# A change to a kernel

A Trainium2 kernel in raw Bass. Each change is traced through the code before it is run; then its result is given, and at the end why.

## The inputs

From the reference program:

~~~python
D_MODEL = 1024
BATCH = 1
SEQ = 1024
DEPTH = 1
DEC_BATCH = 8
DEC_SEQ = 4
PAST_LEN = 256
PAGE_SIZE = 128
N_META = 16
ATT_WIDTH = D_MODEL // 2
POOL_WIDTH = D_MODEL - ATT_WIDTH
N_ATT_HEADS = 4
HEAD_DIM = ATT_WIDTH // N_ATT_HEADS
QK_DIM = HEAD_DIM // 2
ROPE_DIM = QK_DIM // 4
ROPE_THETA = 500000.0
POOL_WINDOWS = (2, 4, 8, 16)
N_POOL_GROUPS = len(POOL_WINDOWS)
POOL_GROUP_DIM = POOL_WIDTH // N_POOL_GROUPS
POOL_STATE = max(POOL_WINDOWS) - 1
IN_WIDTH = 3 * ATT_WIDTH + POOL_WIDTH
N_KEYS = 128
N_EXPERTS = N_KEYS * N_KEYS
PEER_HEADS = 8
PEER_QDIM = 256
PEER_HALF = PEER_QDIM // 2
PEER_TOPK = 16
PEER_BLOCK = 128
Q_BLOCK = 128
EPS = 1e-6
NEG = -1e30
kernel_name = 'hymba_diffattn_pool_peer_step'
_drawn_inputs = setup_inputs
def setup_inputs(seed: int = 0) -> dict:
    key = jax.random.key(seed)
    ks = jax.random.split(key, 26)
    f32 = jnp.float32
    n_pages = PAST_LEN // PAGE_SIZE
    n_pool = (DEC_BATCH * n_pages * 5) // 4
    nrm = lambda k, s, sc: jax.random.normal(k, s, f32) * sc
    gain = lambda k, s: 1.0 + 0.05 * jax.random.normal(k, s, f32)
    perm = jax.random.permutation(ks[5], n_pool)[:DEC_BATCH * n_pages]
    return {
        'x_prompt': nrm(ks[0], (BATCH, SEQ, D_MODEL), 1.0),
        'x_sample': nrm(ks[1], (DEC_BATCH, DEC_SEQ, D_MODEL), 1.0),
        'cache_k': nrm(ks[2], (DEPTH, n_pool, PAGE_SIZE, N_ATT_HEADS, 2 * QK_DIM), 1.0),
        'cache_v': nrm(ks[3], (DEPTH, n_pool, PAGE_SIZE, N_ATT_HEADS, HEAD_DIM), 1.0),
        'state_pool': nrm(ks[4], (DEPTH, DEC_BATCH, POOL_STATE, POOL_WIDTH), 1.0),
        'page_table': perm.reshape(DEC_BATCH, n_pages).astype(jnp.int32),
        'meta_tokens': nrm(ks[6], (N_META, D_MODEL), 1.0),
        'norm1_g': gain(ks[7], (DEPTH, D_MODEL)),
        'w_in': nrm(ks[8], (DEPTH, D_MODEL, IN_WIDTH), D_MODEL ** -0.5),
        'q_norm_g': gain(ks[9], (DEPTH, QK_DIM)),
        'k_norm_g': gain(ks[10], (DEPTH, QK_DIM)),
        'lambda_q1': nrm(ks[11], (DEPTH, QK_DIM), 0.1),
        'lambda_k1': nrm(ks[12], (DEPTH, QK_DIM), 0.1),
        'lambda_q2': nrm(ks[13], (DEPTH, QK_DIM), 0.1),
        'lambda_k2': nrm(ks[14], (DEPTH, QK_DIM), 0.1),
        'subln_g': gain(ks[15], (DEPTH, HEAD_DIM)),
        'w_pool': nrm(ks[16], (DEPTH, N_POOL_GROUPS, POOL_GROUP_DIM, POOL_GROUP_DIM), POOL_GROUP_DIM ** -0.5),
        'b_pool': nrm(ks[17], (DEPTH, N_POOL_GROUPS, POOL_GROUP_DIM), 0.02),
        'pool_scale': gain(ks[18], (DEPTH, POOL_WIDTH)),
        'w_out': nrm(ks[19], (DEPTH, D_MODEL, D_MODEL), D_MODEL ** -0.5),
        'norm2_g': gain(ks[20], (DEPTH, D_MODEL)),
        'w_query': nrm(ks[21], (DEPTH, D_MODEL, PEER_HEADS * PEER_QDIM), D_MODEL ** -0.5),
        'sub_keys': nrm(ks[22], (DEPTH, PEER_HEADS, 2, N_KEYS, PEER_HALF), PEER_HALF ** -0.5),
        'w_u': nrm(ks[23], (DEPTH, N_EXPERTS, D_MODEL), D_MODEL ** -0.5),
        'w_v': nrm(ks[24], (DEPTH, N_EXPERTS, D_MODEL), 0.3),
    }
def setup_inputs(seed=0):
    import zlib
    import numpy as np
    out = dict(_drawn_inputs(seed))
    spreads = {}
    factors = {'b_pool': 3.407}
    for name, (base, spread) in spreads.items():
        noise = np.random.default_rng([zlib.crc32(name.encode()), seed]).standard_normal(out[name].shape)
        drawn = base * np.exp(spread * noise) if base else spread * noise
        out[name] = __import__('jax').numpy.asarray(drawn.astype(out[name].dtype))
    for name, factor in factors.items():
        out[name] = (out[name] * factor).astype(out[name].dtype)
    return out
~~~

## The kernel

This version passes the check below. Parts that the changes do not touch are left out, as marked.

~~~python
import math
from contextlib import ExitStack
import concourse.bass as bass
from concourse import mybir
import numpy as np
F32 = mybir.dt.float32
BF16 = mybir.dt.bfloat16
I32 = mybir.dt.int32
U32 = mybir.dt.uint32
ALU = mybir.AluOpType
ACT = mybir.ActivationFunctionType
AX = mybir.AxisListType
P = 128
# ... lines 14 to 16 left out
HEADS = 4
QK = 64
ROPE = QK // 4
# ... lines 20 to 23 left out
SEQS = 8
NEW = 4
PAST = 256
PAGE = 128
PAGES = PAST // PAGE
TILES = 9
LAST = TILES - 1
TAIL = META + SEQ - LAST * P
ROWS8 = TAIL + SEQS * NEW
KEYS = LAST * P
KTW = KEYS + ROWS8
# ... lines 35 to 39 left out
GROUPS = 2 * PH
# ... lines 41 to 44 left out
LAM_INIT = 0.8 - 0.6 * math.exp(-0.3 * 0)
SLOTS = 5
GRP = 4
SW = PAST + ROWS8
FOLD = 64
ROWSF = FOLD + ROWS8
TOPU = 10
_SHORT = -PICKS % SLOTS
# ... lines 53 to 66 stand in the diff
    flip_x1 = (x1 + 1, x1 + 2)
    r2 = x1 + 2
    route = x1 + 3
    take = (route + DC, route + 2 * DC, route + 3 * DC, route + 4 * DC)
# ... lines 71 to 76 stand in the diff
class Counter:
    def __init__(self, eng):
        self.eng, self.count = eng, {}
    def __call__(self, sem, more=1):
# ... lines 81 to 83 left out
        for sem, n in self.count.items():
            self.eng.sem_inc(sem, -n)
        self.count = {}
def build(nc, x, xT, g1T, w_in, gqk, cs, mt, mst, state, w_pool, b_poolT, scaleT, wqT, skT, g2T, g2b, lams,
          rows01, w_out, subT, mask, mext, msam, ktc, vc, pages, wuv, iota,
          y_all, k_all, v_all, p_last, state_old):
    with ExitStack() as ctx:
# ... lines 91 to 94 left out
        def sem(name):
            return ctx.enter_context(nc.semaphore(name))
# ... lines 97 to 100 left out
        KT = sb("KT", HEADS * KTW)
# ... lines 102 to 108 left out
        ext = sb("ext", 2 * ROWS8 + P)
        emask = sb("emask", ROWS8)
        ident = sb("ident", P)
        fold_id = sb("fold_id", ROWS8)
# ... lines 113 to 117 left out
        dots = sb("dots", SLOTS)
        gel = sb("gel", SLOTS)
# ... lines 120 to 127 left out
        att = maskw
        w_route = big2[:, :].rearrange("p (c n) -> p c n", c=DC)
        KT3 = KT[:, :].rearrange("p (h n) -> p h n", h=HEADS)
# ... lines 131 to 148 left out
        e0, e1, aT, x1n = (work[:, a:a + 1024] for a in (0, 1024, 2048, 3072))
        scores = work[:, 0:2048].rearrange("p (g n) -> p g n", g=GROUPS)
# ... lines 151 to 153 left out
        qT = qpw[:, 0:512].rearrange("p (h n) -> p h n", h=HEADS)
        pyT = qpw[:, 512:1024].rearrange("p (g n) -> p g n", g=HEADS)
# ... lines 156 to 162 left out
        ex0, ex1, exT = ext[:, 0:ROWS8], ext[:, ROWS8:2 * ROWS8], ext[:, 2 * ROWS8:]
# ... lines 164 to 188 left out
        Y = pb("Y", 1024)
        S0 = pb("S0", 1024)
        S1 = pb("S1", 1024)
        T = pb("T", 512)
        O = pb("O", 512)
        S = [S0, S1]
# ... lines 195 to 199 left out
        pe_own, act_own, dve_own, pool_own = sem("pe_own"), sem("act_own"), sem("dve_own"), sem("pool_own")
        c_w_in = [sem(f"c_w_in{c}") for c in range(DC)]
        c_act = sem("c_act")
        c_dve = sem("c_dve")
# ... lines 204 to 242 left out
        x1n_free = sem("x1n_free")
        mask_in = sem("mask_in")
# ... lines 245 to 247 left out
        s_ready = sem("s_ready")
        nm_ready, exp_ready = sem("nm_ready"), sem("exp_ready")
        a_ready, a_used = sem("a_ready"), sem("a_used")
        t_free, t_ready = sem("t_free"), sem("t_ready")
# ... lines 252 to 272 left out
        dot_ready = sem("dot_ready")
        diag_ready = sem("diag_ready")
        y_ready = sem("y_ready")
        y_free = sem("y_free")
# ... lines 277 to 283 stand in the diff
        @block.sync
        def _(sp):
            n = Counter(sp)
# ... lines 287 to 306 left out
            for c in range(DC):
                sp.dma_start(w_in_sb[:, c, :], w_in[c]).then_inc(c_w_in[c], 16)
                if c == 1:
                    sp.dma_start(hgqk, gqk).then_inc(c_dve, 16)
                    sp.dma_start(bpT, b_poolT).then_inc(c_dve, 16)
                    sp.dma_start(scT, scaleT).then_inc(c_dve, 16)
# ... lines 313 to 318 stand in the diff
                    sp.dma_start(hwp, w_pool).then_inc(c_pe, 16)
                    sp.dma_start(hst[0:SEQS * STATE, :], state).then_inc(c_pe, 16)
                    sp.dma_start(hmst[0:SEQS * STATE, :], mst).then_inc(c_pe, 16)
# ... lines 322 to 327 left out
            with sp.Fori(0, LAST // 2) as j:
# ... lines 329 to 333 left out
            head_store(LAST, 0)
# ... lines 335 to 338 left out
            sp.wait_ge(folded, n(folded))
            sp.dma_start(w_out_sb, w_out.rearrange("(c p) n -> p c n", p=P)).then_inc(wo_in, 16)
            def a_load(t):
# ... lines 342 to 349 stand in the diff
                for g in range(SEQS // GRP):
                    sp.dma_start(msam_sb[g], msam[g]).then_inc(sam_in, 16)
                sp.dma_start(sam_q.rearrange("p h n -> p (h n)"), qp_dram[LAST][:, 0:512]).then_inc(sam_in, 16)
                for i in range(2 * SEQS):
                    g, what, b = i // (2 * GRP), (ktc, vc)[i // GRP % 2], i % GRP
                    sp.wait_ge(kv_free, n(kv_free))
                    for j in range(PAGES):
                        at = (GRP * g + b) * PAGES + j
                        page = sp.value_load(pt[0:1, at:at + 1], min_val=0, max_val=ktc.shape[0] - 1)
# ... lines 359 to 363 left out
            def y_out(t):
                r = tile_rows(t)
                sp.wait_ge(y_store, n(y_store))
                sp.dma_start(y_all[t][0:r, :], (aT if r == P else e0)[0:r, :]).then_inc(stored, 16)
# ... lines 368 to 380 stand in the diff
            y_out(LAST)
        @block.gpsimd
        def _(pool):
            n = Counter(pool)
            pool.memset(ident[:, :], 0.0).then_inc(pool_own, 1)
            pool.memset(hp[1], 0.0).then_inc(p0_ready, 1)
            pool.wait_ge(pool_own, n(pool_own))
            pool.affine_select(out=ident[:, :], in_=ident[:, :], compare_op=ALU.not_equal, fill=1.0,
# ... lines 389 to 392 left out
            for base in (0, -FOLD):
                pool.affine_select(out=fold_id[:, :], in_=fold_id[:, :], compare_op=ALU.not_equal, fill=1.0,
                                   base=base, pattern=[[-1, ROWS8]], channel_multiplier=1).then_inc(pool_own, 1)
# ... lines 396 to 400 left out
            def head(par):
                pool.wait_ge(xT_in[par], n(xT_in[par], 16))
                v = hxT[par].rearrange("p (c n) -> p c n", c=DC)
                pool.tensor_tensor(v, v, hg1.unsqueeze(2).to_broadcast([P, DC, P]), ALU.mult).then_inc(pool_own, 1)
                pool.wait_ge(pool_own, n(pool_own))
                pool.sem_inc(xg_ready, 1)
            with pool.Fori(0, LAST // 2):
                head(0)
                head(1)
                n.settle()
            head(0)
            pool.sem_inc(head_over, 1)
            n.settle()
            def gather(r, steps):
                for k in range(steps):
# ... lines 416 to 419 left out
                    pool.wait_ge(slot_free[SLOT[k]], n(slot_free[SLOT[k]]))
                    pool.indirect_dma_start(ring[SLOT[k]][0:r, :], None, wuv,
                                            bass.IndirectOffsetOnAxis(ap=idx_c[0:r, k:k + 1], axis=0)
                                            ).then_inc(landed[SLOT[k]], 16)
                n.settle()
            with pool.Fori(0, LAST):
# ... lines 426 to 428 left out
        def _(pe):
            n = Counter(pe)
            def head(par, first=False, last=False):
                pe.wait_ge(xg_ready, n(xg_ready))
                for q in range(4):
                    pe.wait_ge(z_free, n(z_free))
                    for c in range(DC):
                        if first and q == 0:
                            pe.wait_ge(c_w_in[c], n(c_w_in[c], 16))
                        mm = pe.matmul(zbank[q], hxT[par][:, c * P:(c + 1) * P],
                                       w_in_sb[:, c, q * 512:(q + 1) * 512], start=(c == 0), stop=(c == DC - 1))
                    mm.then_inc(z_ready, 1)
                pe.wait_ge(qk_ready, n(qk_ready))
                pe.wait_ge(qTp_free, n(qTp_free))
                for h in range(HEADS):
                    mm = pe.transpose(qTp[:, h * P:(h + 1) * P], hqk[par][:, h * P:(h + 1) * P], ident[:, :])
                mm.then_inc(qTp_ready, 1)
                pe.wait_ge(kTp_free, n(kTp_free))
                for h in range(HEADS):
                    mm = pe.transpose(kTp[:, h * P:(h + 1) * P], hqk[par][:, 512 + h * P:512 + (h + 1) * P], ident[:, :])
                mm.then_inc(kTp_ready, 1)
                pe.wait_ge(p_ready, n(p_ready))
                pe.wait_ge(mt_in[par], n(mt_in[par], 16))
                for g in range(4):
                    s = slice(g * P, (g + 1) * P)
                    pe.matmul(dTp[:, s], hp[par][:, s], hmt[par][:, s], start=True, stop=False)
                    mm = pe.matmul(dTp[:, s], hp[1 - par][:, s], hmt[par][:, 512 + g * P:512 + (g + 1) * P],
                                   start=False, stop=not last)
                    if last:
                        r = SEQS * STATE
                        mm = pe.matmul(dTp[:, s], hst[0:r, s], hmst[0:r, s], start=False, stop=True)
                mm.then_inc(dTp_ready, 1)
                pe.wait_ge(dT_ready, n(dT_ready))
                pe.wait_ge(py_free, n(py_free))
                for g in range(4):
                    s = slice(g * P, (g + 1) * P)
                    mm = pe.matmul(pyp[:, s], hwp[:, s], hdT[:, s], start=True, stop=True)
                mm.then_inc(py_ready, 1)
                pe.wait_ge(pe_done, n(pe_done))
                pe.sem_inc(in_free, 1)
# ... lines 469 to 471 left out
            head(0, first=True)
            head(1)
            n.settle()
            with pe.Fori(1, LAST // 2):
                head(0)
                head(1)
                n.settle()
            head(0, last=True)
# ... lines 480 to 482 left out
            for j in range(GROUPS):
# ... lines 484 to 486 left out
                bank = S[j % 2]
                for c in range(DC):
                    mm = pe.matmul(bank[:, c * P:(c + 1) * P], wqT_sb[:, j, c * P:(c + 1) * P], skT_sb[:, j, :],
                                   start=True, stop=True)
                mm.then_inc(fold_ready, 1)
# ... lines 492 to 495 left out
            def scores_of(h, u, last):
                c, m = divmod(u, 2)
                r = slice(QK * c, QK * c + QK)
                if h == 0 and u == 0:
                    pe.wait_ge(qp_in, n(qp_in, 16))
                if u == 0:
                    pe.wait_ge(s_free, n(s_free))
                    if last:
                        pe.wait_ge(t_free, n(t_free))
                mm = pe.matmul(S[c][:, m * 512:(m + 1) * 512], qT[r, h, :], KT3[r, h, m * 512:(m + 1) * 512],
                               start=True, stop=True)
                if last and m == 1:
                    mm = pe.matmul(T[:, c * ROWS8:(c + 1) * ROWS8], qT[r, h, :], KT3[r, h, KEYS:KTW],
                                   start=True, stop=True)
                    if c == 0:
                        mm.then_inc(pe_own, 1)
                        pe.wait_ge(pe_own, n(pe_own))
                if m == 1 and last and c == 1:
                    mm.then_inc(s_ready, 2)
# ... lines 515 to 520 stand in the diff
                for i in range(4):
# ... lines 522 to 530 stand in the diff
                    pe.sem_inc(a_used, 1)
                    if h == 0:
                        pe.wait_ge(o_free, n(o_free))
                for b in (2 * u, 2 * u + 1):
                    mm = pe.matmul(O[:, h * P:(h + 1) * P], aT[:, b * P:(b + 1) * P], V3[:, b, h * P:(h + 1) * P],
                                   start=(b == 0), stop=(b == LAST - 1) and not last, skip_group_check=True)
                if u == 3 and last:
                    mm = pe.matmul(O[:, h * P:(h + 1) * P], exT[0:ROWS8, :], V3[0:ROWS8, LAST, h * P:(h + 1) * P],
                                   start=False, stop=True, skip_group_check=True)
                if u == 3 and h == HEADS - 1:
                    mm.then_inc(o_ready, 1)
            def sample_scores(b):
# ... lines 543 to 545 left out
                for h in range(HEADS):
                    lo = P + P * h - (bl * 32 + h * 8)
                    w = QZ[:, lo:lo + P]
                    a, z = (bl == 0 and h == 0), (bl == GRP - 1 and h == HEADS - 1)
                    for i in range(PAGES):
                        pe.matmul(sam_s[:, i * P:(i + 1) * P], w, sam_kv[b % 2][:, (i * HEADS + h) * P:(i * HEADS + h + 1) * P],
                                  start=a and i == 0, stop=z, skip_group_check=True)
                    mm = pe.matmul(sam_s[:, PAST:SW], w, KT3[:, h, KEYS:KTW], start=False, stop=z,
                                   skip_group_check=True)
                mm.then_inc(qz_free, 1)
            def sample_flip():
                pe.wait_ge(sam_a, n(sam_a))
                pe.wait_ge(t_free, n(t_free))
                pe.transpose(T[:, 0:P], Ps[:, 0:P], ident[:, :])
                pe.transpose(T[:, P:2 * P], Ps[:, P:2 * P], ident[:, :])
                pe.transpose(T[0:ROWS8, 2 * P:3 * P], Ps[:, 2 * P:SW], ident[:, :]).then_inc(t_ready, 1)
            def sample_values(b):
                pe.wait_ge(qz_ready, n(qz_ready))
                pe.wait_ge(kv_in[b % 2], n(kv_in[b % 2], 32))
                for h in range(HEADS):
                    z = b == SEQS - 1
                    for i in range(PAGES + 1):
                        lo = P + P * (HEADS * i + h) - (TAIL + NEW * b)
                        if i < PAGES:
                            w, v = AZ[:, lo:lo + P], sam_kv[b % 2][:, i * 512 + h * P:i * 512 + (h + 1) * P]
                        else:
                            w, v = AZ[0:ROWS8, lo:lo + P], V3[0:ROWS8, LAST, h * P:(h + 1) * P]
                        mm = pe.matmul(sam_y[:, h * P:(h + 1) * P], w, v, start=(b == 0 and h == 0 and i == 0),
                                       stop=z and i == PAGES, skip_group_check=True)
                mm.then_inc(qz_free, 1)
            def flip_att():
                pe.wait_ge(att_ready, n(att_ready))
                pe.wait_ge(t_free, n(t_free))
                for h in range(HEADS):
                    mm = pe.transpose(T[:, h * P:(h + 1) * P], att[:, h * P:(h + 1) * P], ident[:, :])
                mm.then_inc(t_ready, 1)
            def project(u):
# ... lines 583 to 586 left out
                lhs = aT[:, c * P:(c + 1) * P] if c < HEADS else pyT[:, c - HEADS, :]
                mm = pe.matmul(S0[:, m * 512:(m + 1) * 512], lhs, w_out_sb[:, c, m * 512:(m + 1) * 512],
                               start=(c == 0), stop=(c == DC - 1), skip_group_check=True)
                if u == 2 * DC - 1:
                    mm.then_inc(proj_ready, 1)
            def flip_x1(m):
                if m == 0:
                    pe.wait_ge(x1_ready, n(x1_ready))
                pe.wait_ge(t_free, n(t_free))
                for i in range(4):
                    b = 4 * m + i
                    mm = pe.transpose(T[:, i * P:(i + 1) * P], x1n[:, b * P:(b + 1) * P], ident[:, :])
                mm.then_inc(t_ready, 1)
            def route(u):
# ... lines 601 to 604 left out
                mm = pe.matmul(route_bank[q], aT[:, c * P:(c + 1) * P], w_route[:, c, q * 512:(q + 1) * 512],
                               start=(c == 0), stop=(c == DC - 1), skip_group_check=True)
                if c == DC - 1:
                    mm.then_inc(route_ready, 1)
            def a_part(k, last=False, samples=False):
                at = Plan
                for h in range(HEADS):
                    for u in at.head(k, at.scores, h):
                        scores_of(h, u, last)
                    for m in at.head(k, at.flip, h):
                        flip(m, last)
                    for u in at.head(k, at.values, h):
                        values(h, u, last)
                if samples:
                    for g in range(SEQS // GRP):
                        s = at.sample0 + at.samplew * g
# ... lines 621 to 627 left out
                if k == at.flip_att:
                    flip_att()
                if at.project <= k < at.project + 2 * DC:
                    project(k - at.project)
                for m in range(2):
                    if k == at.flip_x1[m]:
                        flip_x1(m)
# ... lines 635 to 655 stand in the diff
            with pe.Fori(0, LAST - 1):
                for k in range(PICKS):
                    g_step(k, P, PICKS)
# ... lines 659 to 666 left out
        def _(act):
# ... lines 668 to 670 left out
            act.sem_inc(t_free, 1)
# ... lines 672 to 674 left out
            def head(par, t):
                act.wait_ge(x_in[par], n(x_in[par], 16))
                act.activation(hx[par], hx[par], ACT.Square, accum_out=ss1).then_inc(act_own, 1)
                act.wait_ge(act_own, n(act_own))
                act.activation(rs1, ss1, ACT.Sqrt, scale=1.0 / D, bias=eps).then_inc(sq_ready, 1)
                act.wait_ge(r1_ready, n(r1_ready))
                act.wait_ge(qk_free, n(qk_free))
                for q in range(4):
                    act.wait_ge(z_ready, n(z_ready))
                    dst = [hqk[par][:, 0:512], hqk[par][:, 512:1024], V3[:, t, :], hp[par]][q]
                    act.activation(dst, zbank[q], ACT.Copy, scale=rs1).then_inc(act_own, 1)
                    act.wait_ge(act_own, n(act_own))
                    act.sem_inc(z_free, 1)
                    if q == 1:
                        act.sem_inc(qk_raw, 1)
                    if q == 2:
                        act.wait_ge(ss16_ready, n(ss16_ready))
                        act.activation(rs16, ss16, ACT.Sqrt, scale=1.0 / QK, bias=eps).then_inc(rs16_ready, 1)
                act.sem_inc(p_ready, 1)
                act.sem_inc(v_store, 1)
                act.wait_ge(qTp_ready, n(qTp_ready))
                act.activation(hqp[par][:, 0:512], qTp, ACT.Copy).then_inc(act_own, 1)
                act.wait_ge(act_own, n(act_own))
                act.sem_inc(qTp_free, 1)
                act.sem_inc(qp_store, 1)
                act.wait_ge(dTp_ready, n(dTp_ready))
                act.activation(hdT, dTp, ACT.Copy).then_inc(dT_ready, 1)
            with act.Fori(0, LAST // 2) as j:
                head(0, 2 * j)
                head(1, 2 * j + 1)
                n.settle()
            head(0, LAST)
# ... lines 707 to 712 left out
            def exps(c, last):
                act.wait_ge(nm_ready, n(nm_ready))
                act.activation([e0, e1][c], [e0, e1][c], ACT.Exp, scale=-1.0, bias=nm[:, c:c + 1],
                               accum_out=sums[:, c:c + 1]).then_inc(act_own, 1)
                if last:
                    act.activation([ex0, ex1][c], [ex0, ex1][c], ACT.Exp, scale=-1.0, bias=nm[:, c:c + 1],
                                   accum_out=sums[:, 2 + c:3 + c]).then_inc(act_own, 1)
                act.wait_ge(act_own, n(act_own, 2 if last else 1))
                if c == 1:
                    act.sem_inc(exp_ready, 1)
            def evac(dst, src):
                act.wait_ge(t_ready, n(t_ready))
                act.activation(dst, src, ACT.Copy).then_inc(act_own, 1)
                act.wait_ge(act_own, n(act_own))
                act.sem_inc(t_free, 1)
                act.sem_inc(t_evac, 1)
            def a_part(k, last=False, samples=False):
                at = Plan
# ... lines 731 to 741 stand in the diff
                        s = at.sample0 + at.samplew * g
# ... lines 743 to 749 stand in the diff
                            act.activation(PT[0:ROWS8, 2, :], T[0:ROWS8, 2 * P:3 * P], ACT.Copy).then_inc(act_own, 1)
                            act.wait_ge(act_own, n(act_own, 2))
                            act.sem_inc(t_free, 1)
                            act.sem_inc(pt_ready, 1)
                if k == at.att:
                    act.wait_ge(o_ready, n(o_ready))
                    act.activation(att[:, :], O[:, :], ACT.Copy).then_inc(act_own, 1)
                    act.wait_ge(act_own, n(act_own))
                    act.sem_inc(o_free, 1)
                    act.sem_inc(att_raw, 1)
# ... lines 760 to 775 stand in the diff
                            act.wait_ge(r2_ready, n(r2_ready))
                        act.wait_ge(route_ready, n(route_ready))
                        act.activation(work[:, q * 512:(q + 1) * 512], route_bank[q], ACT.Copy, scale=r2)\
                            .then_inc(act_own, 1)
                        act.wait_ge(act_own, n(act_own))
# ... lines 781 to 783 left out
                if k == at.gate + 1:
                    act.wait_ge(gexp_in, n(gexp_in))
                    act.activation(gate_n[:, :], gate_n[:, :], ACT.Exp).then_inc(gexp_out, 1)
# ... lines 787 to 792 stand in the diff
                    act.wait_ge(act_own, n(act_own))
                    if r < P:
# ... lines 795 to 803 stand in the diff
                act.activation(diag[0:r, s * P:s * P + w], (ident if r == P else fold_id)[0:r, 0:w], ACT.Copy,
                               scale=amp[0:r, s:s + 1]).then_inc(diag_ready, 1)
            for k in range(PICKS):
                a_part(k, samples=True)
            n.settle()
            with act.Fori(0, LAST - 1):
# ... lines 810 to 819 left out
        def _(dve):
# ... lines 821 to 828 left out
            dve.sem_inc(fold_free, 2)
            dve.sem_inc(s_free, 1)
            dve.sem_inc(kv_free, 2)
# ... lines 832 to 838 stand in the diff
                                         op0=ALU.mult, op1=ALU.add, accum_out=lamt[:, i:i + 1]).then_inc(dve_own, 1)
                dve.wait_ge(dve_own, n(dve_own))
            dve.sem_inc(lam_ready, 1)
            n.settle()
            def head(par, t):
                dve.wait_ge(sq_ready, n(sq_ready))
                dve.reciprocal(rs1, rs1).then_inc(r1_ready, 1)
                dve.wait_ge(qk_raw, n(qk_raw))
                qk = hqk[par]
                qk3 = qk.rearrange("p (g n) -> p g n", g=16)
                dve.tensor_tensor(hsq, qk, qk, ALU.mult).then_inc(dve_own, 1)
                dve.wait_ge(dve_own, n(dve_own))
                dve.tensor_reduce(ss16, hsq.rearrange("p (g n) -> p g n", g=16), AX.X, ALU.add).then_inc(ss16_ready, 1)
                dve.wait_ge(rs16_ready, n(rs16_ready))
                dve.reciprocal(rs16, rs16).then_inc(dve_own, 1)
                dve.wait_ge(dve_own, n(dve_own))
                dve.tensor_tensor(qk3, qk3, rs16.unsqueeze(2).to_broadcast([P, 16, QK]), ALU.mult)\
                    .then_inc(dve_own, 1)
                dve.wait_ge(dve_own, n(dve_own))
                dve.tensor_tensor(qk, qk, hgqk, ALU.mult).then_inc(dve_own, 1)
                dve.wait_ge(dve_own, n(dve_own))
                dve.wait_ge(cs_in[par], n(cs_in[par], 16))
                a, b = qk3[:, :, 0:HALF], qk3[:, :, HALF:ROPE]
                cos = hcs[par][:, 0:HALF].unsqueeze(1).to_broadcast([P, 16, HALF])
                sin = hcs[par][:, HALF:ROPE].unsqueeze(1).to_broadcast([P, 16, HALF])
                tmp = [hrope[:, i * 128:(i + 1) * 128].rearrange("p (g n) -> p g n", g=16) for i in range(4)]
                for to, u, w in zip(tmp, (a, b, b, a), (cos, sin, cos, sin)):
                    dve.tensor_tensor(to, u, w, ALU.mult).then_inc(dve_own, 1)
                dve.wait_ge(dve_own, n(dve_own, 4))
                dve.tensor_tensor(a, tmp[0], tmp[1], ALU.subtract).then_inc(dve_own, 1)
                dve.tensor_tensor(b, tmp[2], tmp[3], ALU.add).then_inc(dve_own, 1)
                dve.wait_ge(dve_own, n(dve_own, 2))
                dve.sem_inc(qk_ready, 1)
                dve.sem_inc(k_store, 1)
                dve.wait_ge(kTp_ready, n(kTp_ready))
                w = P if not isinstance(t, int) or t < LAST else ROWS8
                dve.tensor_copy(KT3[:, :, bass.ds(t * P, w)],
                                kTp.rearrange("p (h n) -> p h n", h=HEADS)[:, :, 0:w]).then_inc(dve_own, 1)
                dve.wait_ge(dve_own, n(dve_own))
                dve.sem_inc(kTp_free, 1)
                dve.wait_ge(py_ready, n(py_ready))
                for g in range(4):
                    dve.tensor_scalar(hqp[par][:, 512 + g * P:512 + (g + 1) * P], pyp[:, g * P:(g + 1) * P],
                                      bpT[:, g:g + 1], scT[:, g:g + 1], ALU.add, ALU.mult).then_inc(dve_own, 1)
                dve.wait_ge(dve_own, n(dve_own, 4))
                dve.sem_inc(py_free, 1)
                dve.sem_inc(pe_done, 1)
                dve.sem_inc(qp_store, 1)
            with dve.Fori(0, LAST // 2) as j:
                head(0, 2 * j)
                head(1, 2 * j + 1)
                n.settle()
            head(0, LAST)
            dve.wait_ge(head_over, n(head_over, 4))
            for j in range(GROUPS):
                dve.wait_ge(fold_ready, n(fold_ready))
                dve.tensor_tensor(w_route[:, :, j * P:(j + 1) * P],
                                  S[j % 2][:, :].rearrange("p (c n) -> p c n", c=DC),
# ... lines 897 to 912 left out
            for c in range(HEADS):
                dve.tensor_scalar(w_out_sb[:, c, :], w_out_sb[:, c, :], subc, 1.0 - LAM_INIT, ALU.mult, ALU.mult)\
                    .then_inc(dve_own, 1)
            dve.wait_ge(dve_own, n(dve_own, HEADS))
            dve.sem_inc(wo_ready, 1)
            n.settle()
# ... lines 919 to 925 stand in the diff
                low = nmx if last else nm
                dve.tensor_tensor_reduce(out=[e0, e1][c], in0=S[c][:, :], in1=mask_sb, scale=-(QK ** -0.5),
                                         scalar=3e38, op0=ALU.add, op1=ALU.min,
                                         accum_out=low[:, c:c + 1]).then_inc(dve_own, 1)
                if last:
                    dve.tensor_tensor_reduce(out=[ex0, ex1][c], in0=T[:, c * ROWS8:(c + 1) * ROWS8], in1=emask[:, :],
                                             scale=-(QK ** -0.5), scalar=3e38, op0=ALU.add, op1=ALU.min,
# ... lines 933 to 937 left out
                if c == 1:
                    dve.sem_inc(s_free, 1)
                    if last:
                        dve.sem_inc(t_free, 1)
            def combine(part, last):
# ... lines 943 to 955 left out
                else:
                    dve.scalar_tensor_tensor(e0, e0, rc[:, 0:1], e1, ALU.mult, ALU.add).then_inc(dve_own, 1)
                    if last:
                        dve.scalar_tensor_tensor(ex0, ex0, rc[:, 0:1], ex1, ALU.mult, ALU.add).then_inc(dve_own, 1)
                    dve.wait_ge(dve_own, n(dve_own, 2 if last else 1))
                    dve.sem_inc(a_ready, 1)
            def sample(k, g, s):
                for i in range(GRP):
                    b = GRP * g + i
                    if k == s + 2 * i:
# ... lines 966 to 973 left out
                        for c in range(2):
                            r = slice(QK * c, QK * c + QK)
                            dve.tensor_copy(QZ[r, P:].rearrange("p (h n) -> p h n", h=HEADS)[:, :, c * NEW:(c + 1) * NEW],
# ... lines 977 to 979 left out
                if k == s + 8:
                    dve.wait_ge(qz_free, n(qz_free))
                    dve.sem_inc(kv_free, 1)
                    dve.tensor_tensor_reduce(out=Ps, in0=sam_s, in1=msam_sb[g], scale=-(QK ** -0.5), scalar=3e38,
# ... lines 984 to 993 left out
                for i in range(GRP):
                    b = GRP * g + i
                    if k == s + 12 + 2 * i:
# ... lines 997 to 1001 left out
                        for kind in range(PAGES + 1):
                            r = slice(0, P if kind < PAGES else ROWS8)
# ... lines 1004 to 1021 left out
            def top16(values, indices, source, which, lo):
                m = len(which)
                for g in which:
                    dve.max(values[:, g, lo:lo + 8], source[:, g, :]).then_inc(dve_own, 1)
# ... lines 1026 to 1086 left out
            def a_part(k, last=False, samples=False):
                at = Plan
                for h in range(HEADS):
                    for c in at.head(k, at.scale, h):
                        scale_mask(h, c, last)
                    for part in at.head(k, at.combine, h):
                        combine(part, last)
                        if last and h == HEADS - 1 and part == 1:
                            dve.sem_inc(add_free, 1)
                if samples:
                    for g in range(SEQS // GRP):
                        sample(k, g, at.sample0 + at.samplew * g)
                    if k == at.sample_out:
                        sample_out()
                if k == at.squares:
                    dve.wait_ge(a_used, n(a_used))
                    dve.wait_ge(att_raw, n(att_raw))
                    if last:
                        dve.wait_ge(add_in, n(add_in, 16))
                        dve.tensor_tensor(att[:, :], att[:, :], add_o, ALU.add).then_inc(dve_own, 1)
                        dve.wait_ge(dve_own, n(dve_own))
                    dve.tensor_tensor(e1[:, 0:ATT], att[:, :], att[:, :], ALU.mult).then_inc(dve_own, 1)
                    dve.wait_ge(dve_own, n(dve_own))
                    dve.tensor_reduce(ss4, e1[:, 0:ATT].rearrange("p (h n) -> p h n", h=HEADS), AX.X, ALU.add)\
                        .then_inc(ss4_ready, 1)
                if k == at.norm:
# ... lines 1113 to 1115 left out
                    a3 = att[:, :].rearrange("p (h n) -> p h n", h=HEADS)
                    dve.tensor_tensor(a3, a3, rs4.unsqueeze(2).to_broadcast([P, HEADS, P]), ALU.mult)\
                        .then_inc(att_ready, 1)
                if k == at.x1:
                    dve.wait_ge(x1_in, n(x1_in, 16))
                    dve.wait_ge(proj_ready, n(proj_ready))
                    dve.tensor_tensor(x1n, x1n, S0[:, :], ALU.add).then_inc(dve_own, 1)
# ... lines 1123 to 1126 left out
                if k == at.r2:
# ... lines 1128 to 1131 left out
                if at.top <= k < at.top + 4 * TOPU:
                    top_part(*divmod(k - at.top, TOPU))
                g3 = gate_n[:, :].rearrange("p (h k) -> p h k", h=PH)
                if k == at.gate:
# ... lines 1136 to 1139 left out
                if k == at.gate + 2:
# ... lines 1141 to 1149 left out
            def promote_lo(last=False):
                half = slice(0, PICKS // 2)
                dve.tensor_copy(idx_c[:, half], idx_n[:, half]).then_inc(dve_own, 1)
                dve.wait_ge(dve_own, n(dve_own))
                if last:
                    dve.tensor_copy(idx_c[FOLD:ROWSF, half], idx_n[0:ROWS8, PICKS // 2:]).then_inc(dve_own, 1)
                    dve.wait_ge(dve_own, n(dve_own))
                dve.sem_inc(idx_lo, 1)
            def promote(last=False):
# ... lines 1159 to 1162 left out
                dve.scalar_tensor_tensor(h2c[:, :], x1n, r2, g2w[:, :], ALU.mult, ALU.mult).then_inc(dve_own, 1)
                dve.wait_ge(dve_own, n(dve_own))
                if last:
# ... lines 1166 to 1172 stand in the diff
                dot = dve.tensor_tensor_reduce(out=ring[s][0:r, 0:D], in0=ring[s][0:r, 0:D], in1=h2c[0:r, :],
                                               scale=1.0, scalar=0.0, op0=ALU.mult, op1=ALU.add,
                                               accum_out=dots[0:r, s:s + 1])
                if k < PICKS - 1:
                    dot.then_inc(dot_ready, 1)
                else:
                    dot.then_inc(dve_own, 1)
                    dve.wait_ge(dve_own, n(dve_own))
                    dve.sem_inc(dot_ready, 1)
            def finish(r, last_slot):
                dve.wait_ge(y_ready, n(y_ready))
                dve.sem_inc(slot_free[last_slot], 1)
                dve.tensor_copy((aT if r == P else e0)[0:r, :], Y[0:r, :]).then_inc(dve_own, 1)
                dve.wait_ge(dve_own, n(dve_own))
                dve.sem_inc(y_free, 1)
                dve.sem_inc(y_store, 1)
# ... lines 1189 to 1195 stand in the diff
                    if k == Plan.promote:
                        promote_lo(last)
            def turn(t, last):
                promote(last)
                for k in range(EARLY):
                    g_step(t, k, ROWSF if last else P)
                finish(P, SLOT[PICKS - 1])
# ... lines 1203 to 1206 left out
            for k in range(EARLY):
                g_step(0, k, P)
            n.settle()
            with dve.Fori(0, LAST - 1) as t:
# ... lines 1211 to 1213 left out
            g_rest(LAST - 1, True)
            turn(LAST, True)
            for k in range(EARLY, PICKS // 2):
                g_step(LAST, k, ROWSF)
            finish(ROWS8, SLOT[PICKS // 2 - 1])
def rotary_table():
    pos = np.zeros(TILES * P)
    pos[:META + SEQ] = np.arange(META + SEQ)
    pos[META + SEQ:LAST * P + ROWS8] = PAST + np.arange(SEQS * NEW) % NEW
# ... lines 1223 to 1225 left out
def pool_tables():
    cur = np.zeros((TILES, P, 2, 4, P), np.float32)
    old = np.zeros((SEQS, STATE, 4, P), np.float32)
    for g, w in enumerate(WINDOWS):
        for t in range(TILES):
            for p in range(P if t < LAST else TAIL):
# ... lines 1232 to 1235 left out
        for b in range(SEQS):
            for s in range(NEW):
                p = TAIL + NEW * b + s
                for q in range(s - w + 1, s + 1):
                    if q >= 0:
                        cur[LAST, TAIL + NEW * b + q, 0, g, p] += 1.0 / w
                    else:
                        old[b, STATE + q, g, p] += 1.0 / w
                cur[LAST, p, 0, g, p] -= 1
    return cur.reshape(TILES, P, 1024), old.reshape(SEQS * STATE, 512)
def masks(bf16):
    full = np.full((TILES, P, KEYS), NEG, np.float32)
# ... lines 1248 to 1250 left out
    extra = np.full((P, ROWS8), NEG, np.float32)
# ... lines 1252 to 1261 left out
def kernel(x_prompt, x_sample, cache_k, cache_v, state_pool, page_table, meta_tokens, norm1_g, w_in,
# ... lines 1263 to 1281 left out
    mask, mext, msam = masks(ml_dtypes.bfloat16)
# ... lines 1283 to 1328 left out
~~~

## The check

Each version is built for the chip and then run in the instruction-level simulator with its race detector on. The run must end, and the outputs must be finite and agree with the reference within bounds. A version can fail by a data race, a semaphore race, a deadlock, NaN or inf, wrong values, a read of memory that it has not written, or a refusal by the build. The simulator fills memory that was never written with NaN and refuses most reads of bytes that still belong to an earlier tile.

## Change 1, to the kernel above

~~~diff
--- before.py
+++ after.py
@@ -53,14 +53,14 @@
 _LONG = (PICKS - _SHORT * (SLOTS - 1)) // SLOTS
 SLOT = [s for i in range(_LONG + _SHORT) for s in range(SLOTS - 1 if 10 <= i < 10 + _SHORT else SLOTS)]
 USE = [SLOT[:k + 1].count(SLOT[k]) for k in range(PICKS)]
-EARLY = 2
+EARLY = 1
 class Plan:
     head0, headw = 1, 9
-    scores, scale, exp = (0, 1, 2, 3), (3, 4), (3, 5)
-    combine, flip, values = (6, 7), (8, 9), (10, 11, 12, 13)
+    scores, scale, exp = (0, 1, 2, 3), (3, 4), (5, 5)
+    combine, flip, evac, values = (7, 8), (9, 10, 11), (10, 11, 11), (11, 12, 13, 14)
     sample0, samplew = 1, 20
     sample_out = sample0 + samplew * SEQS // GRP
-    att = head0 + HEADS * headw + 5
+    att = head0 + HEADS * headw + 6
     squares, norm, flip_att = att + 1, att + 3, att + 4
     project = flip_att + 1
     x1 = project + 2 * DC
@@ -71,6 +71,7 @@
     top = take[0] + 1
     gate = top + 4 * TOPU
     promote = PICKS - 10
+    residual, x1n_free = 16, 24
     @classmethod
     def head(cls, k, at, h):
         return [i for i, a in enumerate(at) if k == cls.head0 + cls.headw * h + a]
@@ -277,7 +278,7 @@
         y_store = sem("y_store")
         y_stored = sem("y_stored")
         x1n_read = sem("x1n_read")
-        h2_ready, gate_ready = sem("h2_ready"), sem("gate_ready")
+        gate_ready = sem("gate_ready")
         block = ctx.enter_context(nc.Block())
         def tile_rows(t):
             return P if not isinstance(t, int) or t < LAST else ROWS8
@@ -313,6 +314,7 @@
                     sp.dma_start(g2c, g2T).then_inc(c_dve, 16)
                     sp.dma_start(subc, subT).then_inc(c_dve, 16)
                     sp.dma_start(r01, rows01).then_inc(c_dve, 16)
+                    sp.dma_start(emask[:, :], mext).then_inc(c_dve, 16)
                     sp.dma_start(att[:, 0:256], lams).then_inc(c_dve, 16)
                     sp.dma_start(g2w[:, :], g2b).then_inc(c_dve, 16)
                     sp.dma_start(iota16[:, :], iota).then_inc(c_dve, 16)
@@ -342,8 +344,7 @@
                 sp.wait_ge(a_over, n(a_over))
                 sp.dma_start(mask_sb, mask[t]).then_inc(mask_in, 16)
                 sp.dma_start(qpw[:, :], qp_dram[t]).then_inc(qp_in, 16)
-                if isinstance(t, int) and t == LAST:
-                    sp.dma_start(emask[:, :], mext).then_inc(mask_in, 16)
+            def x_load(t):
                 sp.wait_ge(x1n_free, n(x1n_free))
                 sp.dma_start(x1n, x[t]).then_inc(x1_in, 16)
             def sample_load():
@@ -368,13 +369,16 @@
                 sp.wait_ge(stored, n(stored, 16))
                 sp.sem_inc(y_stored, 1)
             a_load(0)
+            x_load(0)
             sample_load()
+            a_load(1)
             n.settle()
             with sp.Fori(0, LAST - 1) as t:
-                a_load(t + 1)
+                x_load(t + 1)
+                a_load(t + 2)
                 y_out(t)
                 n.settle()
-            a_load(LAST)
+            x_load(LAST)
             sp.wait_ge(add_free, n(add_free))
             sp.dma_start(add_o, sam_dram).then_inc(add_in, 16)
             y_out(LAST - 1)
@@ -515,6 +519,11 @@
                 if m == 1 and not last:
                     mm.then_inc(s_ready, 1)
             def flip(m, last):
+                if m == 2:
+                    if last:
+                        pe.wait_ge(t_free, n(t_free))
+                        pe.transpose(T[0:ROWS8, 0:P], ex0, ident[:, :]).then_inc(t_ready, 1)
+                    return
                 if m == 0:
                     pe.wait_ge(a_ready, n(a_ready))
                 pe.wait_ge(t_free, n(t_free))
@@ -522,9 +531,6 @@
                     b = 4 * m + i
                     mm = pe.transpose(T[:, i * P:(i + 1) * P], e0[:, b * P:(b + 1) * P], ident[:, :])
                 mm.then_inc(t_ready, 1)
-                if m == 1 and last:
-                    pe.wait_ge(t_free, n(t_free))
-                    pe.transpose(T[0:ROWS8, 0:P], ex0, ident[:, :]).then_inc(t_ready, 1)
             def values(h, u, last):
                 if u == 0:
                     pe.wait_ge(t_evac, n(t_evac, 3 if last else 2))
@@ -635,21 +641,21 @@
                 if at.route <= k < at.route + 4 * DC:
                     route(k - at.route)
             def g_step(k, r, steps):
+                s = SLOT[k]
+                w = P if r == P else ROWS8
                 if k == 0:
                     pe.wait_ge(y_free, n(y_free))
-                    pe.wait_ge(h2_ready, n(h2_ready))
-                    for m in range(2):
-                        mm = pe.matmul(Y[:, m * 512:(m + 1) * 512], ident[:, :], x1n[:, m * 512:(m + 1) * 512],
-                                       start=True, stop=False, skip_group_check=True)
-                    mm.then_inc(x1n_read, 1)
                 pe.wait_ge(diag_ready, n(diag_ready))
-                s = SLOT[k]
-                w = P if r == P else ROWS8
                 for m in range(2):
                     mm = pe.matmul(Y[0:w, m * 512:(m + 1) * 512], diag[0:r, s * P:s * P + w],
                                    ring[s][0:r, D + m * 512:D + (m + 1) * 512],
-                                   start=False, stop=(k == steps - 1), skip_group_check=True)
+                                   start=(k == 0), stop=(k == steps - 1), skip_group_check=True)
                 mm.then_inc(slot_free[s] if k < steps - 1 else y_ready, 1)
+                if k == Plan.residual:
+                    for m in range(2):
+                        mm = pe.matmul(Y[0:w, m * 512:(m + 1) * 512], ident[:, 0:w], x1n[:, m * 512:(m + 1) * 512],
+                                       start=False, stop=False, skip_group_check=True)
+                    mm.then_inc(x1n_read, 1)
             for k in range(PICKS):
                 a_part(k, samples=True)
             n.settle()
@@ -731,11 +737,12 @@
                 for h in range(HEADS):
                     for c in at.head(k, at.exp, h):
                         exps(c, last)
-                    for m in at.head(k, at.flip, h):
+                    for m in at.head(k, at.evac, h):
                         if h == 0 and m == 0:
                             act.wait_ge(y_stored, n(y_stored))
-                        evac(aT[:, m * 512:(m + 1) * 512], T[:, :])
-                        if last and m == 1:
+                        if m < 2:
+                            evac(aT[:, m * 512:(m + 1) * 512], T[:, :])
+                        elif last:
                             evac(exT[0:ROWS8, :], T[0:ROWS8, 0:P])
                 if samples:
                     for g in range(SEQS // GRP):
@@ -743,7 +750,7 @@
                         if k == s + 9:
                             act.wait_ge(sam_min, n(sam_min))
                             act.activation(Ps, Ps, ACT.Exp, scale=-1.0, bias=snm, accum_out=ssum).then_inc(sam_exp, 1)
-                        if k == s + 10:
+                        if k == s + 11:
                             act.wait_ge(t_ready, n(t_ready))
                             act.activation(PT[:, 0:2, :], T[:, 0:2 * P].rearrange("p (k n) -> p k n", k=2),
                                            ACT.Copy).then_inc(act_own, 1)
@@ -760,16 +767,16 @@
                 if k == at.squares + 1:
                     act.wait_ge(ss4_ready, n(ss4_ready))
                     act.activation(rs4, ss4, ACT.Sqrt, scale=1.0 / P, bias=eps).then_inc(rs4_ready, 1)
-                if k == at.flip_att:
+                if k == at.flip_att + 1:
                     evac(aT[:, 0:512], T[:, :])
                 if k == at.flip_x1[0]:
                     act.wait_ge(x1_sq, n(x1_sq))
                     act.activation(e0, x1n, ACT.Square, accum_out=ss2).then_inc(act_own, 1)
                     act.wait_ge(act_own, n(act_own))
                     act.activation(rs2, ss2, ACT.Sqrt, scale=1.0 / D, bias=eps).then_inc(rs2_ready, 1)
-                    evac(aT[:, 0:512], T[:, :])
-                if k == at.flip_x1[1]:
-                    evac(aT[:, 512:1024], T[:, :])
+                for m in range(2):
+                    if k == at.flip_x1[m] + 1:
+                        evac(aT[:, m * 512:(m + 1) * 512], T[:, :])
                 for q in range(4):
                     if k == at.take[q]:
                         if q == 0:
@@ -787,6 +794,9 @@
             def g_step(k, r):
                 s = SLOT[k]
                 w = P if r == P else ROWS8
+                act.wait_ge(dot_ready, n(dot_ready))
+                act.activation(gel[0:r, s:s + 1], dots[0:r, s:s + 1], ACT.Gelu).then_inc(act_own, 1)
+                act.wait_ge(act_own, n(act_own))
                 if k == 0:
                     act.wait_ge(gate_ready, n(gate_ready))
                     act.activation(gate_c[:, :], gate_n[:, :], ACT.Copy).then_inc(act_own, 1)
@@ -795,9 +805,6 @@
                         act.activation(gate_c[FOLD:ROWSF, 0:PICKS // 2], gate_n[0:ROWS8, PICKS // 2:], ACT.Copy)\
                             .then_inc(act_own, 1)
                         act.wait_ge(act_own, n(act_own))
-                act.wait_ge(dot_ready, n(dot_ready))
-                act.activation(gel[0:r, s:s + 1], dots[0:r, s:s + 1], ACT.Gelu).then_inc(act_own, 1)
-                act.wait_ge(act_own, n(act_own))
                 act.activation(amp[0:r, s:s + 1], gel[0:r, s:s + 1], ACT.Copy, scale=gate_c[0:r, k:k + 1])\
                     .then_inc(act_own, 1)
                 act.wait_ge(act_own, n(act_own))
@@ -832,7 +839,7 @@
             dve.sem_inc(y_stored, 2)
             dve.sem_inc(x1n_free, 1)
             dve.sem_inc(a_over, 1)
-            dve.wait_ge(c_dve, n(c_dve, 9 * 16))
+            dve.wait_ge(c_dve, n(c_dve, 10 * 16))
             for i in range(2):
                 dve.tensor_tensor_reduce(out=att[:, i * 128:i * 128 + QK], in0=att[:, i * 128:i * 128 + QK],
                                          in1=att[:, i * 128 + QK:(i + 1) * 128], scale=1.0, scalar=0.0,
@@ -919,7 +926,7 @@
             def scale_mask(h, c, last):
                 if c == 0:
                     if h == 0:
-                        dve.wait_ge(mask_in, n(mask_in, 32 if last else 16))
+                        dve.wait_ge(mask_in, n(mask_in, 16))
                     else:
                         dve.wait_ge(a_used, n(a_used))
                 dve.wait_ge(s_ready, n(s_ready))
@@ -1166,7 +1173,6 @@
                     dve.tensor_copy(h2c[FOLD:ROWSF, :], h2c[0:ROWS8, :]).then_inc(dve_own, 1)
                     dve.wait_ge(dve_own, n(dve_own))
                 dve.sem_inc(gate_ready, 1)
-                dve.sem_inc(h2_ready, 1)
             def g_step(t, k, r):
                 s = SLOT[k]
                 dve.wait_ge(landed[s], t * (16 * SLOT.count(s)) + 16 * USE[k])
@@ -1189,7 +1195,7 @@
             def g_rest(t, last):
                 for k in range(EARLY, PICKS):
                     g_step(t, k, P)
-                    if k == EARLY:
+                    if k == Plan.x1n_free:
                         dve.wait_ge(x1n_read, n(x1n_read))
                         dve.sem_inc(x1n_free, 1)
                     a_part(k, last)
~~~

### Trace

1. Hunks in order.
   - Plan: `EARLY` 2→1; exp, combine, flip, evac and values offsets move later; flip gains a third entry; `att` moves to 43; `residual, x1n_free = 16, 24`.
   - Semaphores: `h2_ready` removed.
   - Sync: `emask` load moves to `c_dve`. `a_load` splits into `a_load` (mask_sb, qpw) and `x_load` (x1n), and `a_load` runs one tile further ahead.
   - PE `flip`: the `ex0` transpose into T becomes m == 2.
   - PE `g_step`: k = 0 starts Y; the identity/x1n matmul moves to k = 16.
   - ACT: evacuations of T follow `at.evac`; sample evac at s+11; `flip_att` and `flip_x1` evacs one step later; Gelu placed before the gate copy.
   - DVE: `c_dve` count 10*16; `mask_in` count 16; `h2_ready` inc removed; `x1n_free` at k = 24.

2. `emask` count. The printed `c_dve` loads are hgqk, bpT, scT, g2c, subc, r01, lams, g2w and iota16, which is nine; `emask` makes ten, matching `n(c_dve, 10 * 16)`. The DVE waits for all 160 before any read of `emask`, so `mask_in` needs only 16 per tile. Closed.

3. SP counts. `a_load` runs for 0, 1 and then t+2 = 2..8, nine in all; `x_load` runs for 0, 1..7 and 8, also nine. `x1n_free` gets 1 at the start and one per `g_rest` call, t = 0..7, so nine. Does `y_out(t)` now arrive too late? `y_stored` starts at 2, so the ACT first needs `y_out(0)` for tile 2, in trip 1. `y_out(0)` follows `a_load(2)`, which needs `a_over` from tile 1, in trip 0. It precedes `x_load(2)` of SP trip 1, so no cycle forms there. The line that raises `a_over` inside `a_part` is left out, so the exact release of mask_sb and qpw cannot be read.

4. Y and x1n. Does dropping the opening identity matmul leave Y uncleared? `start=(k == 0)` is issued in each of the two banks of Y after `y_free`. The Trainium skill's PSUM page says that the first matmul clears the written bits of its bank over the quadrants it writes, and later ones add. For r = ROWSF, w = 48, so quadrants 0 and 1 are covered, and the residual writes the same `Y[0:w]`. On 64 last steps, k = 16 is still reached. The x1n read signals `x1n_read`, and the DVE waits for it at k = 24 before `x1n_free`. With `h2_ready` gone, x1n at k = 16 is still safe: diag k = 0 follows the ACT's `gate_ready` wait, which the DVE raises in `promote` after its x1n work. Closed.

5. ACT `g_step(0)`. `dot_ready` now precedes `gate_ready`; the DVE raises `gate_ready` in `promote` and the dot afterwards in the same `turn`, so both arrive. `EARLY = 1` leaves `finish` after dot 0; `finish` waits `y_ready`, which needs steps that were already dotted. Closed.

6. T, ordinary tiles. `act.sem_inc(t_free, 1)` gives the single-bank T one token. Head h starts at B = 1 + 9h. PE: flip 0 at B+9, flip 1 at B+10, values at B+11 to B+14. ACT: evac 0 at B+10, evac 1 at B+11. The sequence is flip 0, evac 0, flip 1, evac 1, and `scores_of` takes no `t_free` when `last` is false. The next head's e0 writes wait `a_used`, raised at B+11 by `values`; its scale is at B+12. No cycle for tiles 0..7. The PE's sample calls are left out, so their step against s+11 cannot be checked.

7. T, last tile. When `last`, T also holds the extra scores:
   `if u == 0: pe.wait_ge(s_free, ...)` then `if last: pe.wait_ge(t_free, n(t_free))`.
   That token returns only in `scale_mask` at c == 1: `if last: dve.sem_inc(t_free, 1)`. Scores of head h+1 start at offset 0, which is k = B+9, the same step as flip 0 of head h. Does the score of the next head take T between the flips of this head?

   Trace h = 0, B = 1:
   - k = 10, PE: the head loop runs h = 0 first, so `flip(0)` waits `t_free`, transposes and raises `t_ready`. Then h = 1 runs `scores_of(1, 0, last)`: `s_free` was given by the DVE at k = 5 (scale offset 4), and it waits for the next `t_free`.
   - k = 11, ACT: `g_step(11)` needs dot 11. The DVE reaches it, since its `a_part(10)` has nothing of the heads to wait for: combine of h = 0 is at 8 and 9, scale of h = 1 at 13 and 14. Slot data for step 11 needs only earlier PE steps. ACT then runs evac 0 and raises `t_free`.
   - PE resumes: `scores_of(1, 0)` consumes that token.
   - k = 11, PE: `g_step(11)` and then h = 0 `flip(1, last)`, whose line is `pe.wait_ge(t_free, n(t_free))`. The token is held by head 1's scores.

8. Can any other engine return it?
   - DVE: it frees T only after `scale_mask(1, 1)` at k = 14; even `scale_mask(1, 0)` at k = 13 waits `a_used`, raised by PE `values(0, 0)` at k = 12, and `s_ready`. For the last tile `s_ready` comes by 2 from `if m == 1 and last and c == 1`, u = 3 of head 1, at PE k = 13. The PE stands at k = 11.
   - ACT: its next evac, m = 1 at k = 12, waits `t_ready`, which only the PE's blocked `flip(1)` would raise. An evac is the only ACT release of T at these steps.
   The PE waits for the DVE, the DVE waits for the PE, and the ACT waits for the PE. The old offsets had flip (8, 9), with flip 1 and the `ex0` flip ahead of `scores_of(h+1, 0)` at step 9, so the token returned first.

9. Could an extra token in the left-out lines save it? T is one 512-column bank, and two tokens would let a flip overwrite unread scores; every printed release pairs with one acquisition. The printed start is one token, and the balance is zero at this point.

10. Remaining places. `att` at 43 follows the last values at 42; `flip_att` at 47 is evacuated at 48 and `flip_x1` at 65, 66 is evacuated at 66, 67, so those T uses alternate correctly. `gate + 2` is 118, equal to `promote`, and `a_part` runs before `promote_lo` in that step. All are before 128.

11. Weighing. Everything for the first eight tiles closes on the printed lines. In the last tile, `scores_of(1, 0, True)` takes the only T token between `flip(0)` and `flip(1)` of head 0, and its release needs PE work behind `flip(1)`. This follows from program order and holds on every schedule, and no earlier certain fault was found. The forecast is a hang at step 11 of the last tile's attention, with the PE waiting on `t_free`.

Verdict before the run: it deadlocks (chance of passing: 4 in 100).

### Result

The version deadlocked.

~~~text
DeadlockException: Deadlock detected!
simulate(): machine quiescent with 22 timeline(s) still parked — deadlock:
  Core 0: PE waits for ACT, ACT waits for PE.
  The program has branches, so an instruction said to be still to come may never run.
  Core 0: PE is stuck at I-3181 (Matmult, kernel.py:532): t_free (Sem179) is 3 and must be >= 4. ACT I-5211 (EventSemaphore, just before kernel.py:731) would add 1, but comes 1 instruction after I-5209, where ACT is stuck; 16 more instructions would add to it; PE I-3117 (EventSemaphore) has lowered it.
  Core 0: ACT is stuck at I-5209 (Activation, kernel.py:731): t_ready (Sem180) is 1 and must be >= 2. PE I-3184 (Matmult, kernel.py:532) would add 1, but comes 3 instructions after I-3181, where PE 
~~~

## Trying a fix

Steps 7 and 8 found it. `t_free` at 3, needing 4, is flip 1 of head 0 after `scores_of(1, 0)` took the third count. The ACT's `t_ready` at 1, needing 2, is evac 1. The printed message is cut after the PE's three-instruction distance.

~~~diff
--- before.py
+++ after.py
@@ -505,14 +505,15 @@
                 if u == 0:
                     pe.wait_ge(s_free, n(s_free))
-                    if last:
-                        pe.wait_ge(t_free, n(t_free))
                 mm = pe.matmul(S[c][:, m * 512:(m + 1) * 512], qT[r, h, :], KT3[r, h, m * 512:(m + 1) * 512],
                                start=True, stop=True)
-                if last and m == 1:
-                    mm = pe.matmul(T[:, c * ROWS8:(c + 1) * ROWS8], qT[r, h, :], KT3[r, h, KEYS:KTW],
-                                   start=True, stop=True)
-                    if c == 0:
-                        mm.then_inc(pe_own, 1)
-                        pe.wait_ge(pe_own, n(pe_own))
+                if last and u == 3:
+                    pe.wait_ge(t_free, n(t_free))
+                    for i in range(2):
+                        half = slice(QK * i, QK * i + QK)
+                        mm = pe.matmul(T[:, i * ROWS8:(i + 1) * ROWS8], qT[half, h, :], KT3[half, h, KEYS:KTW],
+                                       start=True, stop=True)
+                        if i == 0:
+                            mm.then_inc(pe_own, 1)
+                            pe.wait_ge(pe_own, n(pe_own))
                 if m == 1 and last and c == 1:
                     mm.then_inc(s_ready, 2)
~~~

Both extra score products now take T at offset 3 of the next head, B+12, after flips at B+9 to B+11 and their evacuations. The DVE returns T at offset 4, before the next flips. Each head keeps one `t_free` acquisition, one `pe_own` count and two `s_ready` counts; the wait between the row halves remains. Left-out lines and later last-tile work, not yet reached, could hide another fault, but the printed token order closes. Chance of passing: 88 in 100.

The patched version passed the check.

The pass confirms that taking T at u == 3 breaks the cycle and that the new order of the two extra products raises no race; the patched version was not run on a chip. It cures the fault with no wait added. It gives up only the earlier place of the c == 0 product beside u == 1. The flip, exp and evac offsets of the change stay. No other printed place has the same slip.

## Why change 1 failed

The rule is that, in one engine's program order, no second wait for the token of a one-token buffer may stand between a take and the work that the token's return needs. A take may stand ahead of that work, as the u == 0 take did before the change, when nothing between them waits for the same token. It comes from the code's own token count for T. Before the change, flip 1 and the `ex0` flip shared the step of the next head's first scores, and the loop over heads put them first. The Trainium skill's page on hangs lists unsatisfiable semaphore waits as a cause, so a chip would likely hang too (not run).

The trace in hindsight. Step 7 decided it, with step 8 closing the other releases and step 9 the balance; all three hold. Step 3 left the `a_over` release open, and step 6 left the sample calls against s+11 open, because those lines are not printed; the patched version keeps both, and the simulator raised no objection to them. The order of `g_step` and `a_part` inside a step, used in step 7, also rests on left-out lines, but the deadlock does not depend on it.

To carry over. When a software pipeline's offsets are moved past the period between heads, list every taker of a single-token buffer in program order across neighbouring heads, the last-tile branches included, and check that each token's release does not lie behind the next take.
